# A change to a kernel

A Trainium2 kernel in raw Bass. Each change is traced through the code before it is run; then its result is given, and at the end why.

## The inputs

From the reference program:

~~~python
D_MODEL = 1024
BATCH = 1
SEQ = 256
DEPTH = 2
MEM_LEN = 256
POOL_WIDTH = D_MODEL // 2
POOL_GROUPS = 4
POOL_WINDOWS = (2, 4, 8, 16)
POOL_GROUP_IN = POOL_WIDTH // POOL_GROUPS
POOL_GROUP_OUT = D_MODEL // POOL_GROUPS
CONV_WIDTH = D_MODEL // 2
CONV_KERNEL = 31
IN_COLS = POOL_WIDTH + 2 * CONV_WIDTH + 2 * D_MODEL
N_XHEADS = 4
XHEAD_DIM = D_MODEL // N_XHEADS
D_FF = 2816
N_EXPERTS = 8
TOP_K = 2
N_DENSE = (DEPTH + 1) // 2
N_MOE = DEPTH // 2
EPS = 1e-6
kernel_name = "hybrid_pool_conformer_xattn_moe_trunk"
_drawn_inputs = setup_inputs
def setup_inputs(seed: int = 0) -> dict:
    key = jax.random.key(seed)
    ks = iter(jax.random.split(key, 32))
    f32 = jnp.float32
    def w(shape, fan_in):
        return jax.random.normal(next(ks), shape, f32) * (fan_in ** -0.5)
    def gain(shape):
        return 1.0 + 0.01 * jax.random.normal(next(ks), shape, f32)
    def bias(shape):
        return 0.01 * jax.random.normal(next(ks), shape, f32)
    return {
        "x": jax.random.normal(next(ks), (BATCH, SEQ, D_MODEL), f32),
        "mem": jax.random.normal(next(ks), (BATCH, MEM_LEN, D_MODEL), f32),
        "g_mix": gain((DEPTH, D_MODEL)),
        "w_in": w((DEPTH, D_MODEL, IN_COLS), D_MODEL),
        "w_pool": w((DEPTH, POOL_GROUPS, POOL_GROUP_IN, POOL_GROUP_OUT), POOL_GROUP_IN),
        "pool_scale": 1.0 + 0.02 * jax.random.normal(next(ks), (DEPTH, D_MODEL), f32),
        "w_dw": w((DEPTH, CONV_KERNEL, 1, CONV_WIDTH), CONV_KERNEL),
        "b_dw": bias((DEPTH, CONV_WIDTH)),
        "conv_ln_g": gain((DEPTH, CONV_WIDTH)),
        "conv_ln_b": bias((DEPTH, CONV_WIDTH)),
        "w_conv_out": w((DEPTH, CONV_WIDTH, D_MODEL), CONV_WIDTH),
        "w_mix_out": w((DEPTH, D_MODEL, D_MODEL), D_MODEL),
        "g_xattn": gain((DEPTH, D_MODEL)),
        "g_mem": gain((DEPTH, D_MODEL)),
        "w_xq": w((DEPTH, D_MODEL, D_MODEL), D_MODEL),
        "w_xkv": w((DEPTH, D_MODEL, 2 * D_MODEL), D_MODEL),
        "w_xo": w((DEPTH, D_MODEL, D_MODEL), D_MODEL),
        "g_ffn": gain((DEPTH, D_MODEL)),
        "w_ffn_gu": w((N_DENSE, D_MODEL, 2 * D_FF), D_MODEL),
        "w_ffn_down": w((N_DENSE, D_FF, D_MODEL), D_FF),
        "w_router": w((N_MOE, D_MODEL, N_EXPERTS), D_MODEL),
        "b_router": bias((N_MOE, N_EXPERTS)),
        "w_moe_gu": w((N_MOE, N_EXPERTS, D_MODEL, 2 * D_FF), D_MODEL),
        "w_moe_down": w((N_MOE, N_EXPERTS, D_FF, D_MODEL), D_FF),
        "g_final": gain((D_MODEL,)),
    }
def setup_inputs(seed=0):
    import zlib
    import numpy as np
    out = dict(_drawn_inputs(seed))
    spreads = {}
    factors = {'g_mix': 3.067,
     'conv_ln_g': 6.317,
     'conv_ln_b': 4.026,
     'g_xattn': 8.0,
     'g_mem': 8.0,
     'g_final': 185.002,
     'g_ffn': 8.0,
     'b_router': 64.0}
    for name, (base, spread) in spreads.items():
        noise = np.random.default_rng([zlib.crc32(name.encode()), seed]).standard_normal(out[name].shape)
        drawn = base * np.exp(spread * noise) if base else spread * noise
        out[name] = jnp.asarray(drawn.astype(out[name].dtype))
    for name, factor in factors.items():
        out[name] = (out[name] * factor).astype(out[name].dtype)
    return out
~~~

## The kernel

This version passes the check below. Parts that the changes do not touch are left out, as marked.

~~~python
import math
from contextlib import ExitStack
import concourse.bass as bass
from concourse import mybir
F32 = mybir.dt.float32
F32R = mybir.dt.float32r
I32 = mybir.dt.int32
ALU = mybir.AluOpType
ACT = mybir.ActivationFunctionType
X_AXIS = mybir.AxisListType.X
P = 128
EPS = 1e-6
UNIT = 2048
RING_A = 4
RING_M = 11
HL = 3
WARM = 7
WARM_UP = (11, 7)
# ... lines 19 to 26 stand in the diff
        self.of = {}
        self.before = {}
        self.last = [None] * 8
    def add(self, label, bank):
        self.used[bank] += 1
        assert label not in self.of, label
        self.of[label] = (bank, self.used[bank])
        self.before[label], self.last[bank] = self.last[bank], label
# ... lines 35 to 69 left out
def trunk(nc, x, mem, g_mix, w_in, w_pool, pool_scale, w_dw, b_dw, conv_ln_g, conv_ln_b, w_conv_out,
          w_mix_out, g_xattn, g_mem, w_xq, w_xkv, w_xo, g_ffn, w_ffn_gu, w_ffn_down, w_router,
          b_router, w_moe_gu, w_moe_down, g_final, out):
    DEPTH, D = g_mix.shape
    S = x.shape[1]
    KC = D // P
# ... lines 76 to 78 left out
    TAPS = w_dw.shape[1]
# ... lines 80 to 84 left out
    FF = w_ffn_down.shape[1]
    FB = 256
    NB = FF // FB
    NE = w_moe_gu.shape[1]
# ... lines 89 to 91 left out
    NA = len(units)
    index = {u: n for n, u in enumerate(units)}
    MW = [1024, 1024, 512, 256]
    MB = len(MW)
    assert sum(MW) == FF
    F0 = [sum(MW[:b]) for b in range(MB)]
    PIECES = [(b, h) for b in range(MB) for h in range(max(1, MW[b] // 512))]
    MP = len(PIECES)
    piece = {bh: n for n, bh in enumerate(PIECES)}
# ... lines 101 to 106 stand in the diff
    plan.add(("vec2",), 3)
    def norm_id(kind, L):
        return {"mix": (0, 4), "mem": (1, 1), "xattn": (2, 5), "ffn": (3, 6), "final": (7, 7)}[kind][L]
    def plan_norm(kind, L, at=(4, 5, 6, 7), pieces=range(4)):
        for b in pieces:
            plan.add(("norm", norm_id(kind, L), b), at[b])
# ... lines 113 to 116 left out
    for (kind, L, j) in units:
        if kind in ("a", "b"):
# ... lines 119 to 131 left out
        elif kind in ("mix", "xo") and j % 2 == 0:
# ... lines 133 to 148 left out
        if (kind, j) in (("mix", 3), ("q", 0)):
# ... lines 150 to 180 left out
    GATHER_BANK = (1, 6, 7, 4)
    for b in range(4):
        plan.add(("gather", b), GATHER_BANK[b])
    base = list(plan.used)
    per = BankPlan()
# ... lines 186 to 192 stand in the diff
        if b == 1:
            for h in range(2):
                per.add(("hT", 0, h), HT_BANK[h])
        for h in range(2):
            per.add(("u", b, h), U_BANK[h])
# ... lines 198 to 208 left out
    with ExitStack() as ctx:
        def sb(name, shape, dt=F32):
            return ctx.enter_context(nc.sbuf_tensor(name, shape, dt))
        def sem(name):
            return ctx.enter_context(nc.semaphore(name))
        bank = [ctx.enter_context(nc.psum_tensor(f"bank{b}", [P, 512], F32)) for b in range(8)]
        bank_full = [sem(f"bank_full{b}") for b in range(8)]
# ... lines 216 to 225 left out
        _, qTh, _, kTl, vl, arena = share(
# ... lines 227 to 229 left out
        raw = [arena[:, s * UNIT:(s + 1) * UNIT] for s in range(RING_M)]
        at = RING_A * UNIT
# ... lines 232 to 256 left out
        rows = gate_b[:, 0:3 * P].rearrange("p (r n) -> p r n", r=3)
        WH = sb("WH", [P, HL, UNIT], F32R)
        WL = sb("WL", [P, HL, UNIT], F32R)
        xs = sb("xs", [P, NT, D])
        xn = sb("xn", [P, NT, D])
# ... lines 262 to 268 stand in the diff
            [("ysb", [P, D], F32), ("sgm", [P, D], F32)],
            [("upper_r", [P, P], F32R), ("ones_r", [P, P], F32R)])
        hTh, hTl, early_h = share([("hTh", [P, 2, S], F32R), ("hTl", [P, 2, S], F32R)],
                                  [("early_h", [P, D], F32)])
        fin_gain = early1[:, :].rearrange("p (k n) -> p k n", k=KC)
        XH, XF = share([("XH", [P, KC, S], F32R)], [("XF", [P, KC, S], F32)])
# ... lines 275 to 285 left out
        hhm = sh[:, :, :].rearrange("p a b -> p (a b)")
# ... lines 287 to 289 left out
        ident = sb("ident", [P, P])
# ... lines 291 to 348 left out
        raw_landed = [sem(f"raw_landed{s}") for s in range(RING_M)]
        hi_ready, lo_ready, unit_used = sem("hi_ready"), sem("lo_ready"), sem("unit_used")
        x_in = [sem(f"x_in{t}") for t in range(NT)]
        mem_in_s, rows_in, router_in, grow_in, gfin_in = (sem(n) for n in (
            "mem_landed", "rows_in", "router_in", "grow_in", "gfin_in"))
        c_id0, c_id, c_one, c_iota, c_cnt0, c_cnt, c_pad, vec_ready = (sem(n) for n in (
            "const_zeroed", "const_ident", "const_ones", "const_iota", "count_iota", "count_ready",
            "pads_zero", "vec_ready"))
        c_count = sem("const_count")
        c_half, c_eps = sem("const_minus_half"), sem("const_eps")
        sq_done, var_ready, rstd_ready, xn_ready, ht_hi, ht_lo = (sem(n) for n in (
            "sq_done", "var_ready", "rstd_ready", "xn_ready", "ht_hi", "ht_lo"))
        mT_hi, mT_lo, sig_b, cu_ready, gate_ready, pu_ready = (sem(n) for n in (
            "mT_hi", "mT_lo", "sig_b", "cu_ready", "gate_ready", "pu_ready"))
        pool_step, pooled_hi, pooled_lo, zp_ready, conv_step = (sem(n) for n in (
            "pool_step", "pooled_hi", "pooled_lo", "zpool_ready", "conv_step"))
        cen_ready, csq_ready, csum, cstd, crstd, cnorm, csilu, s_hi, s_lo = (sem(n) for n in (
            "conv_centred", "conv_squared", "conv_chunks_summed", "conv_std", "conv_rstd", "conv_normed",
            "conv_silu", "s_hi", "s_lo"))
        pool_tail, gate_scaled = sem("pool_tail"), sem("gate_scaled")
        zc_ready, z_ready, z_hi, z_lo, x_add, kT_ready, v_ready, qT_ready = (sem(n) for n in (
            "zc_ready", "z_ready", "z_hi", "z_lo", "x_add", "kT_ready", "v_ready", "qT_ready"))
        k_hi, k_lo, v_hi, v_lo, q_hi, p_hi = (sem(n) for n in ("k_hi", "k_lo", "v_hi", "v_lo", "q_hi", "p_hi"))
        mx_ready, nmx_ready, p_exp, rden, p_norm, pT_ready, o_hi, o_lo = (sem(n) for n in (
            "mx_ready", "nmx_ready", "p_exp", "rden", "p_norm", "pT_ready", "o_hi", "o_lo"))
        silu_done, h_ready, hT_hi, hT_lo = (sem(n) for n in ("silu_done", "h_ready", "hT_hi", "hT_lo"))
        tab_ready, wrg_ready, xT_early, xT_late, route, ex_ready, sel_ready = (sem(n) for n in (
            "table_ready", "wrg_ready", "xT_early", "xT_late", "route", "ex_ready", "sel_ready"))
        zero_ready, rq_ready, tri_ready, top_ready, x_gained = (sem(n) for n in (
            "zero_ready", "rq_ready", "tri_ready", "top_ready", "x_gained"))
        zeros_set, xrows_zero, dispatch, xrows_out, xg_in, gate_pair = (sem(n) for n in (
            "zeros_set", "xrows_zeroed", "dispatch", "rows_dispatched", "rows_loaded",
# ... lines 381 to 396 stand in the diff
        POOL_STEPS = 2 + 3 * CC
        def full(label):
            b, k = plan.of[label]
            return bank_full[b], k
        def upto(turn, each, first):
            return turn * each + first
        def heavy(turn, each, first):
            if isinstance(turn, int) and turn <= LOOP_FROM:
                return (turn + 1) // 2 * each + first
            return turn * each + (first - LOOP_FROM // 2 * each)
# ... lines 407 to 449 left out
            return full(label) if label else (unit_used, used_at[n])
        def mthrough(i, turn):
            off, label = i // NM, moe_result(i % NM)
            if label:
# ... lines 454 to 471 stand in the diff
        views = ((pu, 0), (s1, 0), (s2, 1), (s1, 0), (s2, 1))
        part = early_h[:, 0:512].rearrange("p (c s) -> p c s", c=2)
        XN = {("mix", 0): 0, ("mem", 0): 1, ("mix", 1): 2, ("ffn", 1): 3}
        def xadd(L, stage, i):
            return 12 * L + {"mix": 0, "xo": 4, "ffn": 8}[stage] + i + 1
# ... lines 477 to 543 left out
        def wdst(kind, slot):
            r = raw[slot]
            if kind in ("a", "b", "pin", "gate", "k", "q"):
                return r.rearrange("p (k n) -> p k n", k=8)
            if kind == "wpool":
                return r[:, 0:1024].rearrange("p (g n) -> p g n", g=4)
            if kind == "gu":
                return r.rearrange("p (k s f) -> p k s f", k=4, s=2)
            if kind == "down":
                return r.rearrange("p (k n) -> p k n", k=2)
# ... lines 554 to 559 stand in the diff
        def width(n):
            return 1024 if n < NA and units[n][0] == "wpool" else UNIT
        block = ctx.enter_context(nc.Block())
        @block.sync
        def _(sp):
            sp.dma_start(xs[:, 0, :], x[0].rearrange("(t p) d -> p t d", p=P)[:, 0]).then_inc(x_in[0], 16)
            sp.dma_start(rows[0:DEPTH * KC, 0, :], g_mix.rearrange("l (k p) -> (l k) p", p=P)).then_inc(gmix_in, 16)
            sp.dma_start(wdst("a", 0)[:, 0:4], wsrc(*units[0])[:, 0:4]).then_inc(first_half, 16)
            sp.dma_start(wdst("a", 0)[:, 4:8], wsrc(*units[0])[:, 4:8]).then_inc(raw_landed[0], 16)
            sp.dma_start(wdst("b", 1), wsrc(*units[1])).then_inc(raw_landed[1], 16)
            r = DEPTH * KC
            for src in (g_xattn, g_mem, g_ffn, pool_scale, b_dw, conv_ln_g, conv_ln_b):
                v = src.rearrange("l (k p) -> (l k) p", p=P)
                sp.dma_start(rows[r:r + v.shape[0], 0, :], v).then_inc(rows_in, 16)
# ... lines 574 to 576 left out
            sp.dma_start(brow[:, :], b_router).then_inc(rows_in, 16)
            for n, (kind, L, j) in list(enumerate(units))[2:]:
                if n == 3:
                    sp.dma_start(mem_in, mem[0].rearrange("(t p) d -> p t d", p=P)).then_inc(mem_in_s, 16)
                if n >= RING_A:
                    sp.wait_ge(lo_ready, n - RING_A + 1)
                dst, src = wdst(kind, n % RING_A), wsrc(kind, L, j)
                if kind == "gu":
                    for s in range(2):
                        sp.dma_start(dst[:, :, s, :], src[:, :, s, :]).then_inc(raw_landed[n % RING_A], 16)
                else:
                    sp.dma_start(dst, src).then_inc(raw_landed[n % RING_A], 16)
            def load_expert_unit(e, i):
                kind, b, q = moe[i]
                s = i % RING_M
                if kind == "down":
                    if b < MB - 1:
                        w = w_moe_down[0].rearrange("e (b p k) n -> e b p (k n)", k=2, p=P)
                        src = w[bass.ds(e, 1), F0[b] // 256 + q].rearrange("o p n -> (o p) n")
                        sp.dma_start(raw[s], src).then_inc(raw_landed[s], 16)
                    else:
                        w = w_moe_down[0].rearrange("e (b k p) n -> e b p k n", k=2, p=P)
                        src = w[bass.ds(e, 1), F0[b] // 256 + q].rearrange("o p k n -> (o p) k n")
                        sp.dma_start(wdst("down", s), src).then_inc(raw_landed[s], 16)
                    return
                w = w_moe_gu[0].rearrange("e (k p) (s f) -> e p k s f", p=P, s=2)
                f0, fw = F0[b], MW[b]
                if kind == "gu":
                    ks = KC * 128 // fw
                    dst = raw[s].rearrange("p (k s f) -> p k s f", s=2, f=fw)
                    for h in range(2):
                        src = w[bass.ds(e, 1), :, ks * q:ks * q + ks, h, f0:f0 + fw].rearrange("o p k f -> (o p) k f")
                        sp.dma_start(dst[:, :, h, :], src).then_inc(raw_landed[s], 16)
                else:
# ... lines 611 to 616 stand in the diff
                    sp.wait_ge(lo_ready, last_dense[i] + 1)
                elif i == RING_A:
                    sp.wait_ge(s_lo, CC * DEPTH)
                    sp.wait_ge(o_lo, 4 * DEPTH)
                load_expert_unit(0, i)
            def slot_free(i, turn):
                if i < RING_M:
# ... lines 624 to 630 stand in the diff
                sp.wait_ge(g_lo, upto(turn, 2, 4))
                sp.dma_start(xg[0:count], xblock[bass.ds(e, 1), 0:count].rearrange("o p d -> (o p) d")
                             ).then_inc(xg_in, 16)
            def rows_of(turn):
                return HALF if turn in LIGHT else P
            def expert_at(i):
                return sp.value_load(order[0:1, i:i + 1], min_val=1, max_val=NE - 1)
            for i in range(RING_M, NM):
                sp.wait_ge(lo_ready, NA + i - RING_M + 1)
                load_expert_unit(0, i)
# ... lines 641 to 646 stand in the diff
                    if i == 22:
                        load_rows(turn + 1, turn, rows_of(turn + 1))
            sp.wait_ge(nit_ready, 1)
            n = sp.value_load(n_it[0:1, 0:1], min_val=NE - 1, max_val=2 * NE - 1)
            with sp.Fori(LOOP_FROM, n) as it:
# ... lines 652 to 671 stand in the diff
                m, t = divmod(r, 2)
                sp.wait_ge(out_ready, r)
                sp.dma_start(out[0].rearrange("(t p) d -> p t d", p=P)[:, t, m * 512:m * 512 + 512],
                             xn[:, t, m * 512:m * 512 + 512]).then_inc(stored, 16)
            sp.wait_ge(stored, 4 * 16)
        LANDS = {"gu": 32}
        landed = [0] * RING_M
        dense_landed = []
        for n, (kind, L, j) in enumerate(units):
            landed[n % RING_A] += LANDS.get(kind, 16)
            dense_landed.append(landed[n % RING_A])
        landed_base = list(landed)
        moe_landed, per_slot = [], [0] * RING_M
# ... lines 685 to 690 stand in the diff
            g.memset(ident[:, :], 0.0).then_inc(c_id0, 1)
            g.memset(upper, 1.0).then_inc(c_id0, 1)
            g.memset(ones, 1.0).then_inc(c_one, 1)
            pool.wait_ge(c_id0, 2)
            g.affine_select(out=ident[:, :], in_=ident[:, :], compare_op=ALU.not_equal, fill=1.0, base=0,
# ... lines 696 to 836 left out
        def _(act):
# ... lines 838 to 921 left out
            for n, (kind, L, j) in enumerate(units):
# ... lines 923 to 1072 left out
                if kind == "down" and j < NB - 2:
                    act.wait_ge(*full(("hT", L, j + 1)))
                    a.activation(hTh[:, :, :], bk(("hT", L, j + 1))[:, :].rearrange("p (c s) -> p c s", c=2),
                                 ACT.Copy).then_inc(hT_hi, 1)
                if kind == "down" and j == NB - 2:
                    act.wait_ge(*full(("hT", L, j + 1)))
                    for t in range(NT):
# ... lines 1080 to 1083 left out
                        a.activation(hTh[:, :, ts],
                                     bk(("hT", L, j + 1))[:, :].rearrange("p (c s) -> p c s", c=2)[:, :, ts],
                                     ACT.Copy).then_inc(hT_hi, 1)
# ... lines 1087 to 1089 left out
            def gather_hi(banks, at_full):
                for b in banks:
# ... lines 1092 to 1095 left out
                    ins.then_inc(g_hi, 1)
# ... lines 1097 to 1100 left out
            a.activation(cnts[:, 3:4], cnts[:, 2:3], ACT.Silu).then_inc(tab_ready, 1)
            act.sem_inc(y_out, 2)
            act.sem_inc(y_stored, 16)
            def rows_hi(b, turn, rows_full, whole, half):
                act.wait_ge(*rows_full)
                if half:
                    ins = a.activation(XF[:, 4 * b:4 * b + 2, P:P + HALF], rows_T(b, turn)[:, 0:2, 0:HALF], ACT.Copy)
                    if not whole:
                        ins.then_inc(g_hi, 1)
                    ins = a.activation(XF[:, 4 * b + 2:4 * b + 4, P:P + HALF], rows_T(b, turn)[:, 2:4, 0:HALF], ACT.Copy)
                    if not whole:
                        ins.then_inc(g_lo, 1)
# ... lines 1113 to 1141 stand in the diff
                if last:
                    return
                act.wait_ge(y_out, upto(turn, 2, 4))
                for m in range(2):
                    act.dma_start(xblock[turn, 0:HALF, m * 512:m * 512 + 512], ysb[m * HALF:m * HALF + HALF, 0:512]
                                  ).then_inc(y_stored, 16)
# ... lines 1148 to 1154 stand in the diff
                    act.wait_ge(*mfull(("g", b, h), turn))
                    act.wait_ge(h_ready, heavy(turn, MP, 2 * NB + before_block[b]))
                    w = min(MW[b], 512)
                    a.activation(sgm[:, h * 512:h * 512 + w], mbk(("g", b, h))[:, 0:w], ACT.Silu).then_inc(silu_done, 1)
                def hT_hi_m(b):
                    for h in range(max(1, MW[b] // 512)):
                        act.wait_ge(*mfull(("hT", b, h), turn))
                        w = min(MW[b], 512)
                        a.activation(hThm[:, h * 512:h * 512 + w], mbk(("hT", b, h))[:, 0:w],
                                     ACT.Copy).then_inc(hT_hi, 1)
# ... lines 1165 to 1167 left out
                for i, (kind, b, q) in enumerate(moe):
# ... lines 1169 to 1182 left out
                    if (kind, b) == ("down", MB - 1):
                        act.wait_ge(y_stored, stored_before(turn))
                        for m in range(2):
                            act.wait_ge(*mfull(("y", m), turn))
                            a.activation(ysb[:, m * 512:m * 512 + 512], bank[3 + m][:, :],
                                         ACT.Copy).then_inc(y_out, 1)
                        act.wait_ge(y_out, upto(turn, 2, 4))
# ... lines 1190 to 1214 left out
        def _(dve):
# ... lines 1216 to 1224 left out
            def lo_expert(i, half):
                if half == 0:
                    dve.wait_ge(hi_ready, NA + i + 1)
                hs = slice(half * 1024, half * 1024 + 1024)
# ... lines 1229 to 1260 left out
            def conv_taps(L, count):
                for _ in range(count):
# ... lines 1263 to 1265 left out
                    half, i = divmod(i, 2 * TAPS)
# ... lines 1267 to 1602 left out
            def gather_lo(banks, want):
                for b in banks:
                    dve.wait_ge(g_hi, want(b))
                    for c in range(2):
                        kk = 2 * b + c
# ... lines 1608 to 1623 left out
            def sort_experts(part):
# ... lines 1625 to 1627 left out
                if part == 1:
# ... lines 1629 to 1631 left out
                    v.tensor_scalar(n_it[:, 0:1], cnts[0:1, 0:1], float(NE), float(NE - 1), ALU.mult, ALU.add
                                    ).then_inc(nit_ready, 1)
# ... lines 1634 to 1643 left out
            def rows_lo(b, turn, whole, half):
                if not whole:
                    return
                dve.wait_ge(g_hi, upto(turn, 2, 4 + b + 1))
                v.tensor_tensor(XL[:, 4 * b:4 * b + 4, 0:P], rows_T(b, turn),
                                XH[:, 4 * b:4 * b + 4, 0:P].bitcast(F32), ALU.subtract).then_inc(g_lo, 1)
            def add_early(p):
                j, m = divmod(p, 2)
                t = j % NT
                ms = slice(m * 512, m * 512 + 512)
                if p == 0:
                    dve.wait_ge(early_in, 2 * NT * 16)
                if j >= NT:
                    dve.wait_ge(early_add, p - 2 * NT + 1)
# ... lines 1658 to 1670 stand in the diff
                        ins = v.tensor_scalar(PM[:, t, :].rearrange("p (r s) -> p r s", r=2),
# ... lines 1672 to 1688 stand in the diff
                    v.tensor_tensor(WL[:, (NA + i) % HL, :], raw[i % RING_M],
                                    WH[:, (NA + i) % HL, :].bitcast(F32), ALU.subtract).then_inc(lo_ready, 1)
                def hT_lo_m(b):
                    for h in range(max(1, MW[b] // 512)):
                        hs = slice(h * 512, h * 512 + min(MW[b], 512))
                        dve.wait_ge(hT_hi, heavy(turn, MP, NB + 1 + piece[b, h] + 1))
                        v.tensor_tensor(hTlm[:, hs], mbk(("hT", b, h))[:, 0:min(MW[b], 512)], hThm[:, hs].bitcast(F32),
                                        ALU.subtract).then_inc(hT_lo, 1)
                def gated(b, h, label, up):
                    hs = slice(h * 512, h * 512 + min(MW[b], 512))
                    dve.wait_ge(silu_done, heavy(turn, MP, 2 * NB + piece[b, h] + 1))
                    dve.wait_ge(*mfull(label, turn))
                    v.tensor_tensor(hhm[:, hs], sgm[:, hs], up, ALU.mult).then_inc(h_ready, 1)
# ... lines 1702 to 1755 left out
        def _(pe):
            te = nc.tensor
# ... lines 1758 to 1937 left out
            def token_major(n, kind, L, j, left_h, left_l, ready=None, between=None, router=False):
# ... lines 1939 to 1942 left out
                for t in range(NT):
# ... lines 1944 to 1946 left out
                    for k in range(4):
                        kk = 4 * kh + k
# ... lines 1949 to 1996 left out
            for n, (kind, L, j) in enumerate(units):
# ... lines 1998 to 2064 left out
                elif kind == "xo":
                    token_major(n, kind, L, j, XH, XL, j < 2 and (lambda k: (o_lo, 4 * L + k // 2 + 1)),
                                router=(L, j) == (1, 3))
                    if (L, j) == (1, 2):
                        for i in range(2):
                            ps = claim(("xT", i))
                            for t in range(NT):
                                pe.wait_ge(x_add, xadd(1, "xo", t))
                                for c in range(2):
                                    kk = 2 * i + c
# ... lines 2075 to 2079 left out
                elif kind == "gu":
# ... lines 2081 to 2084 left out
                    for t in range(NT):
# ... lines 2086 to 2088 left out
                        for k in range(4):
                            kk = 4 * (j % 2) + k
# ... lines 2091 to 2161 left out
            def gather(b):
                ps = claim(("gather", b))
                for t in range(NT):
                    pe.wait_ge(PM0_ready, t + 1)
                    for c in range(2):
                        kk = 2 * b + c
# ... lines 2168 to 2181 left out
            def rows_m(b, turn, ps):
                if isinstance(turn, int) and turn == 0:
                    pe.wait_ge(first_rows, 16)
                else:
                    pe.wait_ge(xg_in, upto(turn, 16, 0))
                for c in range(4):
                    ins = te.transpose(ps[:, c * P:c * P + P], xg[:, (4 * b + c) * P:(4 * b + c) * P + P],
                                       ident[:, :])
                return ins
            def light_tensor(turn, nth, last=False):
                def both(outs, lefts, rights, start, stop):
# ... lines 2193 to 2252 stand in the diff
                        ins.then_inc(PT_turned, 1)
            def turn_tensor(turn, first=False):
                def hT_m(b):
                    for h in range(max(1, MW[b] // 512)):
                        pe.wait_ge(h_ready, heavy(turn, MP, 2 * NB + piece[b, h] + 1))
                        ps = claim_m(("hT", b, h), turn)
                        for c in range(min(MW[b], 512) // P):
                            o = h * 512 + c // 2 * 2 * P
                            cols = hhm[:, o + c % 2:o + 2 * P:2] if b < MB - 1 else hhm[:, o + c * P:o + c * P + P]
                            ins = te.transpose(ps[:, c * P:c * P + P], cols, ident[:, :])
                        done_m(ins, ("hT", b, h))
                for i, (kind, b, q) in enumerate(moe):
                    if first and i < 4:
                        pe.wait_ge(g_lo, i + 1)
                    if first and i == 4:
                        for bb in (0, 5, 2, 3):
                            pe.wait_ge(*read(plan.last[bb]))
                    if not first and i == 0:
                        pe.wait_ge(g_lo, upto(turn, 2, 3))
                    if not first and i == 2:
                        pe.wait_ge(g_lo, upto(turn, 2, 4))
                    if kind == "down" and q % 2 == 0:
                        pe.wait_ge(hT_lo, heavy(turn, MP, NB + 1 + piece[b, q // 2] + 1))
                    pe.wait_ge(lo_ready, heavy(turn, NM, NA + i + 1))
                    wh, wl = WH[:, (NA + i) % HL, :], WL[:, (NA + i) % HL, :]
                    if kind in ("g", "u"):
# ... lines 2279 to 2282 left out
                        for k in range(2):
                            kk = 2 * q + k
# ... lines 2285 to 2292 left out
                    elif kind == "gu":
                        fw, ks = MW[b], KC * 128 // MW[b]
# ... lines 2295 to 2298 left out
                        for k in range(ks):
                            kk = ks * q + k
# ... lines 2301 to 2312 left out
                    else:
# ... lines 2314 to 2316 left out
                        for m in range(2):
                            ps = claim_m(("y", m), turn) if opens else bank[3 + m]
                            ms = slice(m * 512, m * 512 + 512)
                            for k in range(2):
                                ks = slice((2 * q + k) * P, (2 * q + k) * P + P)
# ... lines 2322 to 2369 left out
~~~

## The check

Each version is built for the chip and then run in the instruction-level simulator with its race detector on. The run must end, and the outputs must be finite and agree with the reference within bounds. A version can fail by a data race, a semaphore race, a deadlock, NaN or inf, wrong values, a read of memory that it has not written, or a refusal by the build. The simulator fills memory that was never written with NaN and refuses most reads of bytes that still belong to an earlier tile. The race detector takes semaphore waits and drains, with what follows from them, as order. Queue order serves between TensorE's matmuls and transposes, except in the row-tile case below; on another engine it does not order a compute instruction's write after an earlier compute instruction's read, whatever the distance. It also counts as data races, when nothing orders them, two engines on one PSUM bank and 32-partition quadrant, reads included; two matmuls from different row tiles of one tiling mode into one bank and quadrant; and two Pool instructions in which different Q7 cores both read or both write the same 16 partitions, the cores being counted from each operand's start partition. A wait on an engine's compute instruction covers its earlier compute instructions. Most reads of SBUF or PSUM bytes last written under another tensor's name are refused, padding included.

## Change 1, to the kernel above

~~~diff
--- before.py
+++ after.py
@@ -19,8 +19,7 @@
 HALF = P // 2
 LIGHT = (1, 3, 5, 7)
 LOOP_FROM = 6
-TURN_H = {10: 0, 18: 1, 26: 2, 30: 3}
-TURN_ROWS = {26: 0, 28: 1}
+SEGS = ((0, 512), (512, 512), (1024, 384))
 class BankPlan:
     def __init__(self):
         self.used = [0] * 8
@@ -101,6 +100,7 @@
     before_block = [sum(c < b for c, h in PIECES) for b in range(MB)]
     moe = expert_units(MW)
     NM = len(moe)
+    NS = len(SEGS)
     assert NM % RING_M == 0 and NM % HL == 0
     plan = BankPlan()
     plan.add(("vec",), 3)
@@ -186,7 +186,8 @@
     G_BANK, U_BANK, HT_BANK = (0, 5), (1, 6), (2, 7)
     ROWS_BANK = (6, 1)
     SC_BANK = (0, 5, 2, 6)
-    LIGHT_ROWS = (0, 1)
+    LIGHT_ROWS = (1, 4)
+    LIGHT_G, LIGHT_U = (0, 5, 2), (1, 6, 7)
     for b in range(2):
         for h in range(2):
             per.add(("g", b, h), G_BANK[h])
@@ -262,7 +263,7 @@
         MH, ML, hThm, hTlm, early0, early1, hTf, xT = share(
             [("MH", [P, KC * S], F32R), ("ML", [P, KC * S], F32R)],
             [("hThm", [P, D], F32R), ("hTlm", [P, D], F32R), ("early0", [P, D], F32), ("early1", [P, D], F32)],
-            [("hTf", [P, D], F32)],
+            [("hTf", [P, 2 * D], F32)],
             [("xT", [P, KC, S], F32)])
         SH, SL, ysb, sgm, upper_r, ones_r = share(
             [("SH", [P, CC, S], F32R), ("SL", [P, CC, S], F32R)],
@@ -381,16 +382,18 @@
             "gate_pair"))
         y_out, y_stored, early_go, early_in, early_add = (sem(n) for n in (
             "y_evicted", "y_stored", "early_go", "early_in", "early_added"))
-        nit_ready, cur_ready, PM_ready, PM0_ready, PT_ready, g_hi, g_lo, out_ready, stored = (
-            sem(n) for n in ("nit_ready", "cur_ready", "PM_ready", "PM0_ready", "PT_ready", "gather_hi",
+        nit_ready, PM_ready, PM0_ready, PT_ready, g_hi, g_lo, out_ready, stored = (
+            sem(n) for n in ("nit_ready", "PM_ready", "PM0_ready", "PT_ready", "gather_hi",
                              "gather_lo", "out_ready", "stored"))
         first_half, hi_half, lo_half, gmix_in, first_hi, first_lo = (sem(n) for n in (
             "first_half", "hi_half", "lo_half", "gmix_in", "first_hi", "first_lo"))
         gained, out_scaled = sem("gained"), sem("out_scaled")
         order_ready, first_rows, scatter_done = (sem(n) for n in ("order_ready", "first_rows", "scatter_done"))
-        light_used, light_g, light_u, light_y, light_silu, light_h, light_T, light_hT = (sem(n) for n in (
-            "light_unit_used", "light_g_done", "light_u_done", "light_y_done", "light_silu_done", "light_h_ready",
+        light_used, light_gu, light_y, light_silu, light_h, light_T, light_hT = (sem(n) for n in (
+            "light_part_used", "light_gu_done", "light_y_done", "light_silu_done", "light_h_ready",
             "light_hT_turned", "light_hT_ready"))
+        light_landed = [sem(f"light_landed{s}") for s in range(RING_M)]
+        LIGHT_DOWN = (0, 1, 2, 8, 3, 4, 5, 9, 6, 7, 10)
         light_rows, PT_turned = sem("light_rows_turned"), sem("PT_turned")
         ROUTE_RANK, ROUTE_DIFF, ROUTE_COUNT, ROUTE_PICK, ROUTE_SORT = 9, 12, 13, 14, 24
         DISPATCH_STEPS = 41
@@ -454,18 +457,11 @@
                 b, k = per.of[label]
                 return bank_full[b], heavy(turn, per.used[b], off * per.used[b] + base[b] + k)
             return unit_used, heavy(turn, used_per, off * used_per + used_base + moe_used[i % NM])
-        def light_result(i):
-            kind, b, q = moe[i]
-            if kind in ("g", "u") and q == 3:
-                return light_g if kind == "g" else light_u
-            if kind == "gu" and q == MW[b] // 128 - 1:
-                return light_u
-            return light_y if (kind, b) == ("down", MB - 1) else light_used
-        def light_through(i, nth):
-            s = light_result(i)
-            per_turn = [light_result(j) is s for j in range(NM)]
-            extra = {id(light_g): MB - 2}.get(id(s), 0)
-            return s, nth * (sum(per_turn) + extra) + sum(per_turn[:i + 1])
+        def light_through(stage, k, nth):
+            last = k == (10 if stage == 2 else KC - 1)
+            if last:
+                return (light_y, nth + 1) if stage == 2 else (light_gu, nth * 2 * NS + stage * NS + NS)
+            return light_used, nth * 24 + 7 * stage + k + 1
         xn_b = xn[:, :, :].rearrange("p t d -> p (t d)")
         s1 = xn_b[:, 0:W1].rearrange("p (c s) -> p c s", c=CC)
         s2 = xn_b[:, W1:W1 + W2].rearrange("p (c s) -> p c s", c=CC - 1)
@@ -554,6 +550,8 @@
             return r.rearrange("p (k n) -> p k n", k=4)
         def gathered(b):
             return bank[GATHER_BANK[b]][:, :].rearrange("p (c s) -> p c s", c=2)[:, :, 0:P]
+        def light_sg(j):
+            return (sgm[:, 0:512], sgm[:, 512:1024], hhm[:, 0:384])[j]
         def rows_T(b, turn):
             at = LIGHT_ROWS if isinstance(turn, int) and turn in LIGHT else ROWS_BANK
             return bank[at[b]][:, :].rearrange("p (c s) -> p c s", c=4)
@@ -611,6 +609,34 @@
                     h = 0 if kind == "g" else 1
                     src = w[bass.ds(e, 1), :, 2 * q:2 * q + 2, h, f0:f0 + fw].rearrange("o p k f -> (o p) k f")
                     sp.dma_start(raw[s].rearrange("p (k f) -> p k f", k=2), src).then_inc(raw_landed[s], 16)
+            def load_light_row(e, stage, r):
+                w = w_moe_gu[0].rearrange("e (k p) (s f) -> e k s p f", p=P, s=2)
+                src = w[bass.ds(e, 1), r, stage].rearrange("o p f -> (o p) f")
+                sp.dma_start(arena[:, r * FF:r * FF + FF], src).then_inc(light_landed[r], 16)
+            def load_light_down(e, u):
+                half = FF // 2
+                if u == 10:
+                    w = w_moe_down[0].rearrange("e (h f) n -> e f h n", h=2)
+                    src = w[bass.ds(e, 1), half - P:half].rearrange("o p h n -> (o p) h n")
+                    sp.dma_start(wdst("down", u), src).then_inc(light_landed[LIGHT_DOWN[u]], 16)
+                    return
+                f0 = u // 5 * half + u % 5 * 256
+                src = w_moe_down[0][bass.ds(e, 1), f0:f0 + 256].rearrange("o (p k) n -> (o p) (k n)", k=2)
+                sp.dma_start(raw[u], src).then_inc(light_landed[LIGHT_DOWN[u]], 16)
+            def load_light_turn(e, turn, nth, last=False):
+                for r in range(KC):
+                    u = (r * FF + FF - 1) // UNIT
+                    sp.wait_ge(lo_ready, heavy(turn, NM, max(NA - RING_M + u + 1, 0 if isinstance(turn, int) else
+                                                             LOOP_FROM // 2 * NM)))
+                    load_light_row(e, 0, r)
+                for r in range(KC):
+                    sp.wait_ge(*light_through(0, r, nth))
+                    load_light_row(e, 1, r)
+                    if r == 4 and not last:
+                        load_rows(turn + 1, turn, rows_of(turn + 1))
+                for u in range(11):
+                    sp.wait_ge(*light_through(1, (u * UNIT + UNIT - 1) // FF, nth))
+                    load_light_down(e, u)
             last_dense = {i: max(n for n in range(NA) if n % RING_A == i) for i in range(RING_A)}
             for i in (0, 3, 1, 4, 5, 2, *range(6, RING_M)):
                 if i < RING_A:
@@ -624,7 +650,7 @@
                     i, turn = i + NM, turn - 1
                 i -= RING_M
                 if isinstance(turn, int) and turn in LIGHT:
-                    sp.wait_ge(*light_through(i, LIGHT.index(turn)))
+                    sp.wait_ge(*light_through(2, i - NM + RING_M, LIGHT.index(turn)))
                 else:
                     sp.wait_ge(lo_ready, heavy(turn, NM, NA + i + 1))
             def load_rows(e, turn, count=P):
@@ -641,6 +667,9 @@
             sp.wait_ge(order_ready, 1)
             for turn in range(1, LOOP_FROM):
                 e = expert_at(turn + 1)
+                if turn in LIGHT:
+                    load_light_turn(e, turn, LIGHT.index(turn))
+                    continue
                 for i in range(NM):
                     slot_free(i, turn)
                     load_expert_unit(e, i)
@@ -652,20 +681,14 @@
                 e = sp.value_load(order[0:1, bass.ds(it - LOOP_FROM, 1)], min_val=0, max_val=NE - 1)
                 for i in range(NM):
                     if i < RING_M:
-                        sp.wait_ge(*light_through(NM - RING_M + i, LIGHT.index(LOOP_FROM - 1)))
+                        sp.wait_ge(*light_through(2, i, LIGHT.index(LOOP_FROM - 1)))
                         sp.wait_ge(lo_ready, heavy(it, NM, max(NA + i - RING_M + 1, LOOP_FROM // 2 * NM)))
                     else:
                         slot_free(i, it)
                     load_expert_unit(e, i)
                     if i == 22:
                         load_rows(it + 1, it)
-            e = expert_at(NE)
-            for i in range(NM):
-                if i < RING_M:
-                    sp.wait_ge(lo_ready, heavy(n, NM, max(NA + i - RING_M + 1, LOOP_FROM // 2 * NM)))
-                else:
-                    sp.wait_ge(*light_through(i - RING_M, LIGHT.index(NE - 1)))
-                load_expert_unit(e, i)
+            load_light_turn(expert_at(NE), n, LIGHT.index(NE - 1), True)
             sp.dma_start(fin_gain, g_final.rearrange("(o k p) -> o k p", o=1, p=P).to_broadcast([P, KC, P])
                          ).then_inc(gfin_in, 16)
             for r in range(1, 4):
@@ -685,6 +708,14 @@
         for i, (kind, b, q) in enumerate(moe):
             per_slot[i % RING_M] += LANDS.get(kind, 16)
             moe_landed.append(per_slot[i % RING_M])
+        def heavy_landed(i, turn):
+            s = i % RING_M
+            return raw_landed[s], heavy(turn, per_slot[s], landed_base[s] + moe_landed[i])
+        def row_in(stage, r, nth):
+            return light_landed[r], (48 * nth + 16 * stage) + 16
+        def down_in(u, nth):
+            s = LIGHT_DOWN[u]
+            return light_landed[s], 48 * nth + 48 if s < KC else 16 * nth + 16
         @block.gpsimd
         def _(pool):
             g = nc.gpsimd
@@ -1113,29 +1144,19 @@
                 if whole:
                     a.activation(XH[:, 4 * b:4 * b + 4, 0:P], rows_T(b, turn), ACT.Copy).then_inc(g_hi, 1)
             def light_scalar(turn, nth, last=False):
-                def silu(b):
-                    act.wait_ge(light_g, nth * MB + b + 1)
-                    w = MW[b] // 2
-                    a.activation(sgm[:, b % 2 * 512:b % 2 * 512 + w], bank[G_BANK[b % 2]][:, 0:w], ACT.Silu
-                                 ).then_inc(light_silu, 1)
-                def hT_copy(b):
-                    act.wait_ge(light_T, nth * MB + b + 1)
-                    w = MW[b] // 2
-                    a.activation(hTf[:, b % 2 * 512:b % 2 * 512 + w], bank[HT_BANK[b % 2]][:, 0:w], ACT.Copy
-                                 ).then_inc(light_hT, 1)
-                for b in range(MB - 1):
-                    silu(b)
-                    hT_copy(b)
+                for j in range(NS):
+                    act.wait_ge(light_gu, nth * 2 * NS + j + 1)
+                    a.activation(light_sg(j), bank[LIGHT_G[j]][:, 0:SEGS[j][1]], ACT.Silu).then_inc(light_silu, 1)
+                for j, (o, w) in enumerate(SEGS):
+                    act.wait_ge(light_T, nth * NS + j + 1)
+                    a.activation(hTf[:, o:o + w], bank[LIGHT_G[j]][:, 0:w], ACT.Copy).then_inc(light_hT, 1)
                 if last:
-                    silu(MB - 1)
                     act.wait_ge(PT_turned, 1)
                     a.activation(PT, bank[LIGHT_ROWS[0]][:, 0:S].rearrange("p (t s) -> p t s", t=NT),
                                  ACT.Copy).then_inc(PT_ready, 1)
                 else:
                     for b in range(2):
                         rows_hi(b, turn, (light_rows, 2 * nth + b + 1), True, False)
-                    silu(MB - 1)
-                hT_copy(MB - 1)
                 act.wait_ge(y_stored, stored_before(turn))
                 act.wait_ge(light_y, nth + 1)
                 a.activation(ysb[:, 0:512], bank[3][:, :], ACT.Copy).then_inc(y_out, 2)
@@ -1148,7 +1169,7 @@
             def turn_scalar(turn, next_rows):
                 def hi_m(i):
                     s = i % RING_M
-                    act.wait_ge(raw_landed[s], upto(turn, per_slot[s], landed_base[s] + moe_landed[i]))
+                    act.wait_ge(*heavy_landed(i, turn))
                     act.wait_ge(*mthrough(i - HL, turn))
                     a.activation(WH[:, (NA + i) % HL, :], raw[s], ACT.Copy).then_inc(hi_ready, 1)
                 def silu(b, h):
@@ -1658,13 +1679,6 @@
                 v.scalar_tensor_tensor(xs[:, t, ms], early[j][:, ms], early_gate[:, j:j + 1], xs[:, t, ms],
                                        ALU.mult, ALU.add).then_inc(early_add, 1)
             def light_vector(turn, nth, last=False):
-                def gated(b):
-                    w = MW[b] // 2
-                    hs = slice(b % 2 * 512, b % 2 * 512 + w)
-                    dve.wait_ge(light_silu, nth * MB + b + 1)
-                    dve.wait_ge(light_u, nth * MB + b + 1)
-                    v.tensor_tensor(hhm[:, hs], sgm[:, hs], bank[U_BANK[b % 2]][:, 0:w], ALU.mult).then_inc(light_h, 1)
-                gated(0)
                 if last:
                     dve.wait_ge(dispatch, DISPATCH_STEPS)
                     for t in range(NT):
@@ -1672,17 +1686,15 @@
                                               iota[:, 0:HALF].unsqueeze(1).to_broadcast([P, 2, HALF]),
                                               cur[:, 0, t:t + 1], None, ALU.is_equal)
                     ins.then_inc(PM_ready, 1)
-                gated(1)
-                if last:
                     for p in range(4 * NT):
                         add_early(p)
-                gated(2)
-                if last:
-                    gated(3)
-                    return
-                for b in range(2):
-                    rows_lo(b, turn, True, False)
-                gated(3)
+                for j, (o, w) in enumerate(SEGS):
+                    dve.wait_ge(light_silu, nth * NS + j + 1)
+                    dve.wait_ge(light_gu, nth * 2 * NS + NS + j + 1)
+                    v.tensor_tensor(light_sg(j), light_sg(j), bank[LIGHT_U[j]][:, 0:w], ALU.mult).then_inc(light_h, 1)
+                if not last:
+                    for b in range(2):
+                        rows_lo(b, turn, True, False)
             def turn_vector(turn, next_rows):
                 def lo_m(i):
                     dve.wait_ge(hi_ready, heavy(turn, NM, NA + i + 1))
@@ -2193,60 +2205,42 @@
                     for r in range(2):
                         ins = te.matmul(outs[r * HALF:r * HALF + HALF], lefts, rights[r], start=start, stop=stop)
                     return ins
-                def hT_m(b):
-                    pe.wait_ge(light_h, nth * MB + b + 1)
-                    ps = bank[HT_BANK[b % 2]]
-                    for c in range(MW[b] // 2 // P):
-                        o = b % 2 * 512 + c // 2 * 2 * P
-                        cols = hhm[:, o + c % 2:o + 2 * P:2] if b < MB - 1 else hhm[:, o:o + P]
-                        ins = te.transpose(ps[:, c * P:c * P + P], cols, ident[:, :])
+                for stage, banks in enumerate((LIGHT_G, LIGHT_U)):
+                    for r in range(KC):
+                        if stage == 0 and r in (0, 4):
+                            pe.wait_ge(g_lo, upto(turn, 2, 3 + r // 4))
+                        pe.wait_ge(*row_in(stage, r, nth))
+                        for j, (o, w) in enumerate(SEGS):
+                            at = r * FF + o
+                            ins = both(bank[banks[j]][:, 0:w], XF[:, r, P:P + HALF],
+                                       (arena[:, at:at + w], arena[:, at + FF // 2:at + FF // 2 + w]), r == 0, r == KC - 1)
+                            if r == KC - 1:
+                                ins.then_inc(light_gu, 1)
+                        if r < KC - 1:
+                            ins.then_inc(light_used, 1)
+                for j, (o, w) in enumerate(SEGS):
+                    pe.wait_ge(light_h, nth * NS + j + 1)
+                    for c in range(w // P):
+                        f = c // 2 * 2 * P
+                        cols = light_sg(j)[:, f + c % 2:f + 2 * P:2] if 4 * j + c < 10 else light_sg(j)[:, f:f + P]
+                        ins = te.transpose(bank[LIGHT_G[j]][:, c * P:c * P + P], cols, ident[:, :])
                     ins.then_inc(light_T, 1)
-                for i, (kind, b, q) in enumerate(moe):
-                    if i == 0:
-                        pe.wait_ge(g_lo, upto(turn, 2, 3))
-                    if i == 2:
-                        pe.wait_ge(g_lo, upto(turn, 2, 4))
-                    s = i % RING_M
-                    pe.wait_ge(raw_landed[s], upto(turn, per_slot[s], landed_base[s] + moe_landed[i]))
-                    w = raw[s]
-                    if kind in ("g", "u"):
-                        ps = bank[(G_BANK if kind == "g" else U_BANK)[b % 2]]
-                        for k in range(2):
-                            kk = 2 * q + k
-                            o = k * 1024
-                            ins = both(ps, XF[:, kk, P:P + HALF], (w[:, o:o + 512], w[:, o + 512:o + 1024]),
-                                       kk == 0, kk == KC - 1)
-                    elif kind == "gu":
-                        fw, ks = MW[b], KC * 128 // MW[b]
-                        hw = fw // 2
-                        for k in range(ks):
-                            kk = ks * q + k
-                            for h, banks in enumerate((G_BANK, U_BANK)):
-                                o = k * 2 * fw + h * fw
-                                ins = both(bank[banks[b % 2]][:, 0:hw], XF[:, kk, P:P + HALF],
-                                           (w[:, o:o + hw], w[:, o + hw:o + fw]), kk == 0, kk == KC - 1)
-                                if h == 0 and kk == KC - 1:
-                                    ins.then_inc(light_g, 1)
-                    else:
-                        if (b, q) == (0, 0):
-                            pe.wait_ge(y_out, upto(turn, 2, 2))
-                        if q == 0:
-                            pe.wait_ge(light_hT, nth * MB + b + 1)
-                        wide = MW[b] // 512 or 1
-                        for k in range(2):
-                            if b < MB - 1:
-                                o = b % 2 * 512 + (q % wide * 2 + k) * P + q // wide * HALF
-                            else:
-                                o = b % 2 * 512 + k * HALF
-                            ins = both(bank[3], hTf[:, o:o + HALF],
-                                       (w[:, k * 1024:k * 1024 + 512], w[:, k * 1024 + 512:k * 1024 + 1024]),
-                                       (b, q, k) == (0, 0, 0), (b, k) == (MB - 1, 1))
-                    ins.then_inc(light_result(i), 1)
-                    if i in TURN_H:
-                        hT_m(TURN_H[i])
-                    if i in TURN_ROWS and not last:
-                        rows_m(TURN_ROWS[i], turn, bank[LIGHT_ROWS[TURN_ROWS[i]]]).then_inc(light_rows, 1)
-                    if i == 29 and last:
+                pe.wait_ge(y_out, upto(turn, 2, 2))
+                for u in range(11):
+                    if u in (0, 2, 4):
+                        pe.wait_ge(light_hT, nth * NS + u // 2 + 1)
+                    pe.wait_ge(*down_in(u, nth))
+                    w = raw[u]
+                    for k in range(2):
+                        o = (2 * (u % 5) + k) * P + u // 5 * HALF if u < 10 else 10 * P + k * HALF
+                        ins = both(bank[3], hTf[:, o:o + HALF],
+                                   (w[:, k * 1024:k * 1024 + 512], w[:, k * 1024 + 512:k * 1024 + 1024]),
+                                   (u, k) == (0, 0), (u, k) == (10, 1))
+                    ins.then_inc(light_y if u == 10 else light_used, 1)
+                    if u in (5, 7) and not last:
+                        b = u // 2 - 2
+                        rows_m(b, turn, bank[LIGHT_ROWS[b]]).then_inc(light_rows, 1)
+                    if u == 7 and last:
                         pe.wait_ge(PM_ready, 1)
                         for t in range(NT):
                             ins = te.transpose(bank[LIGHT_ROWS[0]][:, t * P:t * P + P], PM[:, t, :], ident[:, :])
~~~

### Trace

1. Hunks in order.
   - `TURN_H` and `TURN_ROWS` give way to `SEGS` (0:512, 512:1024, 1024:1408). `NS` = 3.
   - `LIGHT_ROWS` becomes banks 1 and 4. `LIGHT_G` is 0, 5, 2 and `LIGHT_U` is 1, 6, 7.
   - `hTf` widens to 2048 columns.
   - `cur_ready`, `light_g` and `light_u` go. `light_gu`, `light_landed[0..10]` and `LIGHT_DOWN` come.
   - `light_through` is recounted by stage, and `light_sg` is added.
   - SP gains row loads and down loads, and its slot waits change.
   - `raw_landed` waits go through `heavy_landed`. `row_in` and `down_in` are new.
   - The light ACT, DVE and PE bodies are rewritten.

2. Bytes of the row loads. `arena[:, r * FF:r * FF + FF]` for r = 0..7 ends at 8*2816 = 22528. The eleven `raw` slots end at 11*2048 = 22528, and both are views of `arena`, so neither bounds nor names differ. `src` for one r and stage is [128, 2816], the same shape as the destination.

3. First reuse of heavy slots by rows. Row 0 covers slots 0 and 1 and waits for u = 2815//2048 = 1. Row 4 ends at 14079, u = 6. Row 7 gives u = 10. The blocks of `MW` make NM = 12+12+6+3 = 33, so slot u was last read by unit 22+u. At turn 1, `heavy` gives 33+NA-11+u+1, exactly that unit. For `n` it gives (n-3)*33 plus the first term, and the heavy turns before n number 3+(n-6) = n-3. The `max` with 99 can only strengthen the wait. NA comes to about 107 from the weight sizes, so the wait stays reachable. A lo step follows `hi_ready`, so both readers are covered.

4. `light_used` per turn: 7 in stage 0, 7 in stage 1 and 10 for down u = 0..9, so 24. `nth * 24 + 7 * stage + k + 1` matches. The final r in each stage raises `light_gu` three times, giving 6 per turn; stage 0 ends at 6nth+3 and stage 1 at 6nth+6. Down u = 10 raises `light_y`, matching `nth + 1`.

5. Can two DMAs share one `light_landed` in flight? Stage 1 row r is issued after PE has consumed stage 0 row r, which waited for the full 16. Down u waits for row (2048u+2047)//2816: 0,1,2,2,3,4,5,5,6,7,7 for u = 0..10. The semaphores are 0,1,2,8,3,4,5,9,6,7,10. Every index below 8 is no greater than the row consumed, and 8, 9, 10 carry only down loads. Thresholds 48nth+48 and 16nth+16 fit. The same row numbers are the last rows each `raw[u]` overlaps, so the overwrites are ordered too.

6. Refill after a light turn. `slot_free(i, 2)` with i < 11 moves to i+33-11 in turn 1, and `i - NM + RING_M` returns i. Slot i waits for down unit i, which PE executes after every row. The loop at 6 uses nth = 2 for turn 5.

7. `heavy_landed`: light turns no longer increment `raw_landed`. Turn 2 gives one `per_slot`; the loop gives it-3. For slot 4 the base is zero, so the symbolic offset is negative. Is that a build fault? `heavy(turn, MP, NB + 1 + piece[b, h] + 1)` with NB = 11 and MP = 6 already gives 13-18 = -5 on DVE in the base. The run-time value is positive: it = 6 gives three turns' worth plus the unit.

8. Arithmetic of the halves. `both` puts columns o.. in partitions 0-63 and 1408+o.. in 64-127. Segment 2 is 384 wide: c = 0, 1 are interleaved over 0:256, and c = 2 takes 256:384. Block 2*(u%5)+k holds rows 256*(u%5)+2p+k, which is how `(p k) n` loads down rows. `u//5*HALF` selects the half. Unit 10 loads rows 1280..1407 of both halves as k = h, against `10 * P + k * HALF`. The values agree, and `light_hT` waits 1, 2, 3 at u = 0, 2, 4 precede blocks 0, 4, 8.

9. PSUM on entry. Heavy G and U readers are covered because PE waited on `h_ready`, and hT readers by `hT_lo`. The rows in banks 6 and 1 are covered by `g_lo` at r = 0 and r = 4, both before stage 1 writes `LIGHT_U`. Inside the turn, silu reads bank 0 once `light_gu` shows it finished, while PE is in other banks. The transposes re-enter bank 0 after `light_h`, which follows both silu and the DVE product. The two matmuls of `both` write different quadrants with full K, hence one row tile.

10. New rows banks. At u = 5, b = 0 writes bank 1; at u = 7, b = 1 writes bank 4. Bank 1's DVE reader ended before `light_h`, and PE passed `light_hT`. Bank 4 held the preceding heavy `y`; `pe.wait_ge(y_out, upto(turn, 2, 2))` is 4 at turn 1, namely the initial 2 plus two evictions. In the next heavy turn, `g_lo` waits at i = 0 and i = 2 precede reuse of banks 1 and 4. The other G and U banks had their readers waited for by PE already.

11. Wider `hTf`. Its 1024:1408 now overlies `hTlm`, but `early0` starts at 2048. The group maximum stays 4096 columns. Could a light copy overwrite a live `hTlm`? It waits on `light_T`, after PE's heavy reads. In reverse, the next DVE write to `hTlm` waits through `hT_hi` for later PE work, and block 0 rewrites all 1024 columns before any read.

12. `sgm` and `hhm`. ACT now writes `hhm[:, 0:384]`. Earlier readers are PE transposes, finished before `light_gu`, and DVE's earlier writes fed those transposes. The in-place product waits on `light_silu`. PE reads after `light_h`. The next heavy silu waits for a PE result of that later turn, so the writes to `sgm` are ordered, and `hhm` follows through `silu_done`.

13. `xg`. `load_rows` at r == 4 waits on `g_lo` for the preceding transposes, and `rows_m` waits on 16*turn. No wait runs backward: down units never precede the rows in the SP stream, and stage-1 row loading waits on stage-0 consumption.

14. Last turn. DVE makes PM and the early sums before its first product. Does `early_in` depend on light work? Its issuing lines are left out; the printed light bodies do not raise `early_in`. PM goes to bank 1 after `PM_ready`, whose bank reader has ended. Old PM readers precede heavy results that DVE has waited for.

15. `fin_gain` lies in `early1`. The new SP order ends at `light_gu`, which does not include `add_early`. The old last wait was for unit 21. By the old `hT` points (10, 18, 26) it lay before `gated(2)`, so it did not include those adds either. Which buffers `early` names is left out, so no new fault is shown.

16. Weighing: slots, counts, banks and layouts all close on printed lines. The riskiest new access is the down load over row bytes, closed by `sp.wait_ge(*light_through(1, (u * UNIT + UNIT - 1) // FF, nth))`. The residual risk is the moved early work with its unseen issuers. The forecast is a pass, and otherwise most likely a data race in the last turn.

Verdict before the run: it passes the check (chance of passing: 77 in 100).

### Result

The version passed the check. It also gave the right result on a Trainium2 chip.

## Why change 1 passed

A near version failed with a semaphore race:

~~~text
SemaphoreRace: PE (I-11114) waits for semaphore $247 light_landed4 >= 32, which can be met by SP (I-451) (incremented it to 32) and also by SP (I-501) (incremented it to 48): on hardware the wait may pass after either.
~~~

From that version to this one:

~~~diff
--- before.py
+++ after.py
@@ -394,5 +394,5 @@
             "light_hT_turned", "light_hT_ready"))
         light_landed = [sem(f"light_landed{s}") for s in range(RING_M)]
-        LIGHT_DOWN = (0, 1, 2, 8, 4, 5, 6, 9, 3, 7, 10)
+        LIGHT_DOWN = (0, 1, 2, 8, 3, 4, 5, 9, 6, 7, 10)
         light_rows, PT_turned = sem("light_rows_turned"), sem("PT_turned")
         ROUTE_RANK, ROUTE_DIFF, ROUTE_COUNT, ROUTE_PICK, ROUTE_SORT = 9, 12, 13, 14, 24
~~~

The easiest place to break is the sharing of `light_landed[0..7]` between gate/up rows and down loads. `load_light_down` waits for `light_through(1, (u * UNIT + UNIT - 1) // FF, nth)`, which for u = 0..10 means stage-1 rows 0,1,2,2,3,4,5,5,6,7,7 consumed. `LIGHT_DOWN = (0, 1, 2, 8, 3, 4, 5, 9, 6, 7, 10)` gives each of those loads either that same row's semaphore or one of 8, 9, 10, which no row uses. PE has therefore already passed the row's wait for 48nth+32 before the down load can add 16.

In the near version, u = 4 used semaphore 4 after only row 3 was consumed. PE's wait for row 4, `light_landed4 >= 32` with nth = 0, could then be met at 32 by SP (I-451), likely the stage-1 row 4 load, or at 48 by SP (I-501), likely the down load. The message shows which rule failed there: when DMAs raise the semaphore, an increment that a wait does not count must be ordered after that wait or after the increments that it counts. The DMA page of the Trainium skill describes the hazard for two DMAs in flight on one semaphore: the later one's early engine completions can fill the count. In that version u = 5 and u = 6 also ran one row ahead of their semaphores; the message does not name them.

The trace in hindsight. The forecast was right. Step 5 decided it: it lists the consumed rows and the semaphore indices side by side, and the near version breaks just that comparison at u = 4. NM = 33, the 24 increments of `light_used`, the -5 in step 7 and the 4 for `y_out` all recount. Step 3's figure of about 107 for NA rests on weight sizes, because the unit list is left out. Steps 14 and 15 rest on left-out lines about `early_in` and `early`; the passing run shows no deadlock and no reported race there, though the unseen reason stays unseen. Step 16 ranks the byte overwrite highest; the same wait line closes it and, with `LIGHT_DOWN`, the semaphore reuse.

To carry over. When loads of two kinds share completion semaphores, list for each later load which earlier waits its issue condition proves passed, or whose counted increments it proves made, and check that every wait on its semaphore that does not count this load is among them.
